# A change to a kernel

A Trainium2 kernel in raw Bass. Each change is traced through the code before it is run; then its result is given, and at the end why.

## The inputs

From the reference program:

~~~python
D_MODEL = 1024
BATCH = 1
SEQ = 512
DEPTH = 1
DEC_BATCH = 8
DEC_SEQ = 1
PAST_LEN = 4096
PAGE_SIZE = 128
CHUNK = 128
A_HEADS = 8
A_HEAD_DIM = D_MODEL // A_HEADS
A_WIDTH = A_HEADS * A_HEAD_DIM
B_HEAD_DIM = 64
B_HEADS = D_MODEL // B_HEAD_DIM
B_WIDTH = B_HEADS * B_HEAD_DIM
W_LORA = 64
A_LORA = 64
G_LORA = 128
SHIFT_WIDTH = 3 * B_WIDTH + W_LORA + A_LORA + G_LORA
OFF_U = 0
OFF_V = A_WIDTH
OFF_SHIFT = 2 * A_WIDTH
OFF_GATE_A = OFF_SHIFT + SHIFT_WIDTH
OFF_GATE_B = OFF_GATE_A + D_MODEL
IN_COLS = OFF_GATE_B + D_MODEL
N_GROUPS = 4
EXPERTS_PER_GROUP = 8
N_EXPERTS = N_GROUPS * EXPERTS_PER_GROUP
TOP_K = 2
D_EXPERT = 256
RMS_EPS = 1e-6
LN_EPS = 1e-5
GN_EPS = 64e-5
kernel_name = 'hybrid_sgu_rwkv7_hmoe_step'
~~~

The reference program's inputs, by name, type and shape:

~~~text
x_prompt: float32 [1, 512, 1024]
x_sample: float32 [8, 1, 1024]
state_wkv: float32 [1, 8, 16, 64, 64]
state_shift: float32 [1, 8, 3328]
norm_mix_w: float32 [1, 1024]
w_in: float32 [1, 1024, 7424]
sgu_ln_w: float32 [1, 8, 128]
sgu_ln_b: float32 [1, 8, 128]
sgu_w_s: float32 [1, 8, 128, 128]
sgu_b: float32 [1, 8, 128]
rwkv_mu: float32 [1, 3328]
w_lora_up: float32 [1, 64, 1024]
w_bias: float32 [1, 1024]
a_lora_up: float32 [1, 64, 1024]
a_bias: float32 [1, 1024]
g_lora_up: float32 [1, 128, 1024]
k_k: float32 [1, 1024]
k_a: float32 [1, 1024]
r_k: float32 [1, 16, 64]
lnx_w: float32 [1, 16, 64]
lnx_b: float32 [1, 16, 64]
proj_a: float32 [1, 1024, 1024]
proj_b: float32 [1, 1024, 1024]
w_out: float32 [1, 1024, 1024]
norm_ffn_w: float32 [1, 1024]
router_group: float32 [1, 1024, 4]
router_group_bias: float32 [1, 4]
router_expert: float32 [1, 1024, 32]
router_expert_bias: float32 [1, 32]
moe_w_gate: float32 [1, 32, 1024, 256]
moe_w_up: float32 [1, 32, 1024, 256]
moe_w_down: float32 [1, 32, 256, 1024]
norm_final_w: float32 [1024]
~~~

## The kernel

This version passes the check below. Parts that the changes do not touch are left out, as marked.

~~~python
import math
from contextlib import ExitStack
import concourse.bass as bass
from concourse import mybir
F32 = mybir.dt.float32
I32 = mybir.dt.int32
ALU = mybir.AluOpType
ACT = mybir.ActivationFunctionType
AX = mybir.AxisListType
P = 128
D = 1024
NK = D // P
TP = 512
TS = 8
T = TP + TS
# ... lines 16 to 24 left out
OFF_V = D
OFF_SHIFT = 2 * D
SHIFT = 3 * D + 256
NSH = SHIFT // P
OFF_GA = OFF_SHIFT + SHIFT
OFF_GB = OFF_GA + D
NE = 32
# ... lines 32 to 39 stand in the diff
VEC = {name: (n * NP, NSH if name == "rwkv_mu" else NP) for n, name in enumerate(VEC_NAMES)}
NVEC = (len(VEC_NAMES) - 1) * NP + NSH
class Steps:
    def __init__(self, eng, sem, base=0):
        self.eng, self.sem, self.n, self.base = eng, sem, 0, base
    def did(self, ins):
        ins.then_inc(self.sem, 1)
        self.n += 1
    def wait(self):
        self.eng.wait_ge(self.sem, self.base + self.n)
# ... lines 50 to 58 left out
    for _ in range(3):
        step.did(eng.tensor_tensor(t, y, y, ALU.mult))
        step.wait()
        step.did(eng.scalar_tensor_tensor(out=t, in0=t, scalar=-0.5, in1=x, op0=ALU.mult, op1=ALU.mult))
        step.wait()
        step.did(eng.scalar_tensor_tensor(out=y, in0=t, scalar=1.5, in1=y, op0=ALU.add, op1=ALU.mult))
# ... lines 65 to 70 left out
    start, rows = VEC[name]
    return m.vecs[:, start:start + rows]
def open_phase(nc):
    ctx, sems = ExitStack(), []
    def sem(name):
        sems.append(nc.alloc_semaphore(name))
        return sems[-1]
# ... lines 78 to 81 left out
    return ctx, (lambda n, s, d=F32: ctx.enter_context(nc.sbuf_tensor(n, s, d))), \
        (lambda n, s, d=F32: ctx.enter_context(nc.psum_tensor(n, s, d))), sem
def constants(eng, m, step, s_ident):
    def select(view, op, base, pattern, cm, fill):
        step.wait()
        step.did(eng.affine_select(out=view, in_=view, compare_op=op, fill=fill, base=base,
                                   pattern=pattern, channel_multiplier=cm))
# ... lines 89 to 97 left out
    eng.sem_inc(s_ident, 1)
# ... lines 99 to 102 left out
    for half in range(2):
        rows = m.causal[HD * half:HD * (half + 1), :]
# ... lines 105 to 117 left out
def phase_tokens(nc, m, a):
    ctx, sb, ps, sem = open_phase(nc)
    with ctx:
        x = sb("x_tok", [P, NT + 1, D])
        sq = sb("x_sq", [P, D])
        rows = sb("vec_rows", [P, P])
# ... lines 124 to 126 left out
        half = sb("x_half", [P, NT + 1])
# ... lines 128 to 130 left out
        s_x = [sem(f"t_x{j}") for j in range(NT + 1)]
# ... lines 132 to 135 left out
        block = ctx.enter_context(nc.Block())
        @block.gpsimd
        def _(eng):
            constants(eng, m, Steps(eng, s_const), s_ident)
        @block.sync
        def _(eng):
            for j in range(NT):
                eng.dma_start(x[:, j, :], a["x_prompt"][0, j * P:(j + 1) * P, :]).then_inc(s_x[j], 16)
            eng.dma_start(x[0:TS, NT, :], a["x_sample"][:, 0, :]).then_inc(s_x[NT], 16)
        @block.scalar
        def _(eng):
            for name, (start, n) in VEC.items():
                ap = m.flat[name]
                eng.dma_start(rows[start:start + n, :], ap.rearrange("(r c) -> r c", c=P)).then_inc(s_vec, 16)
            eng.dma_start(shift_rows[:, :], a["state_shift"][0]).then_inc(s_shift, 16)
            eng.wait_ge(s_zero, 1)
            for j in range(NT + 1):
                n = P if j < NT else TS
                eng.wait_ge(s_x[j], 16)
                if j:
                    eng.wait_ge(s_sq, j)
                eng.activation(sq[0:n, :], x[0:n, j, :], ACT.Square, accum_out=ms[0:n, j:j + 1]).then_inc(s_sq, 1)
        @block.vector
        def _(eng):
# ... lines 160 to 165 left out
            eng.tensor_scalar(ms[:, :], ms[:, :], 1.0 / D, RMS_EPS, ALU.mult, ALU.add).then_inc(s_ms, 1)
# ... lines 167 to 180 left out
        def _(eng):
            eng.wait_ge(s_ident, 1)
            eng.wait_ge(s_vec, 16 * len(VEC))
            eng.transpose(psv[:, 0:NVEC], rows[0:NVEC, :], m.ident[0:NVEC, 0:NVEC]).then_inc(s_vt, 1)
# ... lines 185 to 188 left out
            for j in range(NT + 1):
                n = P if j < NT else TS
                eng.wait_ge(s_scaled, j + 1)
                for h in range(2):
                    if j >= 2:
                        eng.wait_ge(s_xe, 2 * (j - 2) + h + 1)
                    for k in range(4):
                        kk = 4 * h + k
# ... lines 197 to 203 left out
    step.did(eng.scalar_tensor_tensor(out=out, in0=diff[:, :], scalar=mu, in1=cols[:, 1:T + 1],
                                      op0=ALU.mult, op1=ALU.add))
# ... lines 206 to 214 left out
def phase_lora_inputs(nc, m, a):
    ctx, sb, ps, sem = open_phase(nc)
    with ctx:
# ... lines 218 to 227 left out
        s_p, s_e, s_step, s_xs, s_t = (sem("l_" + n) for n in ("p", "e", "step", "xs", "t"))
        block = ctx.enter_context(nc.Block())
        @block.sync
        def _(eng):
            for n in range(2):
                at = OFF_SHIFT + 3 * D + n * P
                eng.dma_start(w[:, n], w_cols(a["w_in"], slice(at, at + P))).then_inc(s_w[n], 16)
            eng.dma_start(ws[:, :, :], a["sgu_w_s"][0].rearrange("h t s -> t h s")).then_inc(s_ws, 16)
        @block.gpsimd
        def _(eng):
            eng.wait_ge(s_ws, 16)
            eng.affine_select(out=ws[:, :, :], in_=ws[:, :, :], compare_op=ALU.is_ge, fill=0.0, base=0,
                              pattern=[[0, NP], [-1, P]], channel_multiplier=1).then_inc(s_wm, 1)
        @block.tensor
        def _(eng):
            for n in range(2):
                eng.wait_ge(s_w[n], 16)
                project(eng, psp[:, n], w[:, n], m.xT).then_inc(s_p, 1)
            eng.wait_ge(s_wm, 1)
            for h in range(NP):
                last = eng.transpose(psw[:, h // 4, (h % 4) * P:(h % 4 + 1) * P], ws[:, h, :], m.ident[:, :])
            last.then_inc(s_wt, 1)
            eng.wait_ge(s_we, 1)
            eng.matmul(ps0[:, 0:NP], m.ones[0:1, :], m.wst[0:1, :, 0], start=True, stop=True).then_inc(s_wt, 1)
        @block.scalar
        def _(eng):
            for n in range(2):
                eng.wait_ge(s_p, n + 1)
                eng.activation(split(cols[:, n, 1:T + 1]), halves(psp[:, n]), ACT.Copy).then_inc(s_e, 1)
            eng.wait_ge(s_xs, 1)
            eng.activation(m.lora_in[0:HD, :], xs[0:HD, 0, :], ACT.Tanh)
            eng.activation(m.lora_in[HD:P, :], xs[HD:P, 0, :], ACT.Copy)
            eng.wait_ge(s_xs, 2)
            eng.activation(m.gate_in[:, :], xs[:, 1, :], ACT.Tanh, scale=0.5).then_inc(s_t, 1)
# ... lines 262 to 283 left out
    ctx, sb, ps, sem = open_phase(nc)
# ... lines 285 to 307 left out
        block = ctx.enter_context(nc.Block())
# ... lines 309 to 442 left out
def phase_chunks(nc, m, a):
    ctx, sb, ps, sem = open_phase(nc)
    with ctx:
# ... lines 446 to 454 left out
        X = sb("ck_X", [P, NP, P])
# ... lines 456 to 464 left out
        s_eo, s_tb, s_nt, s_w, s_xz, s_rhs, s_u, s_y, s_s = \
# ... lines 466 to 469 left out
        block = ctx.enter_context(nc.Block())
# ... lines 471 to 726 left out
        def _(eng):
            eng.wait_ge(s_sto, G)
            eng.dma_start(a["new_wkv_prompt"][0, 0].rearrange("(n e) i j -> i n e j", e=2),
                          sto[:, :, :].rearrange("i n (e j) -> i n e j", e=2)).then_inc(s_out, 16)
            eng.wait_ge(s_out, 16)
def phase_sample_vectors(nc, m, a):
    ctx, sb, ps, sem = open_phase(nc)
    with ctx:
        tok = sb("sv_tok", [TS, 6, D])
        sh = sb("sv_sh", [3 * NSH, 3, P])
        pst = ps("sv_ps", [P, 6, 512])
        psh = ps("sv_psh", [P, 512])
        s_w, s_t, s_e, s_h, s_he, s_out, s_q = (sem("v_" + n) for n in ("w", "t", "e", "h", "he", "out", "q"))
        block = ctx.enter_context(nc.Block())
        @block.scalar
        def _(eng):
            eng.activation(m.lw_sample[:, :, :], m.lw_sample[:, :, :], ACT.Exp).then_inc(s_w, 1)
            for n in range(6):
                eng.wait_ge(s_t, n + 1)
                eng.activation(tok[:, n, :].rearrange("b (h c) -> b h c", h=2), pst[0:TS, 2 * (n % 3):2 * (n % 3) + 2, :],
                               ACT.Copy).then_inc(s_e, 1)
# ... lines 748 to 762 left out
        def _(eng):
            eng.wait_ge(s_h, 1)
            eng.tensor_copy(sh[:, :, :], psh[0:3 * NSH, 0:3 * P].rearrange("r (n c) -> r n c", n=3)).then_inc(s_he, 1)
        @block.sync
        def _(eng):
            eng.wait_ge(s_he, 1)
            eng.dma_start(a["new_shift_prompt"][0, 0].rearrange("(c p) -> c p", p=P), sh[0:NSH, 0, :]).then_inc(s_out, 16)
            eng.dma_start(a["new_shift_sample"][0, 0:2].rearrange("t (c p) -> (t c) p", p=P), sh[NSH:3 * NSH, 0, :]).then_inc(s_out, 16)
            for n in range(1, 3):
                eng.dma_start(a["new_shift_sample"][0, 3 * n - 1:3 * n + 2].rearrange("t (c p) -> (t c) p", p=P), sh[:, n, :])\
                   .then_inc(s_out, 16)
            eng.wait_ge(s_e, 6)
            eng.dma_start(m.d_sample.rearrange("n b c -> b n c"), tok[:, :, :]).then_inc(s_q, 16)
            eng.wait_ge(s_q, 16)
            eng.dma_start(m.sv[:, :, :], m.d_sample.rearrange("n b (h j) -> (b h) n j", j=HD)).then_inc(m.s_sv, 16)
            eng.wait_ge(s_out, 64)
def phase_gating(nc, m, a):
    ctx, sb, ps, sem = open_phase(nc)
    with ctx:
# ... lines 782 to 786 left out
        gu = sb("uv_gu", [P, T])
# ... lines 788 to 793 left out
        half = sb("uv_half", [P, NT + 1])
        pause = sb("uv_pause", [P, 1])
        gate = sb("uv_gate", [P, T])
# ... lines 797 to 802 left out
        pst = ps("uv_pst", [P, 512])
# ... lines 804 to 813 left out
        block = ctx.enter_context(nc.Block())
# ... lines 815 to 954 left out
        def _(eng):
# ... lines 956 to 959 left out
            r, wd, k, v, aa, b = (m.sv[:, n, :] for n in range(6))
# ... lines 961 to 981 left out
            eng.sem_inc(s_sdone, 1)
# ... lines 983 to 985 left out
            eng.sem_inc(s_y, 1)
def load_merge(eng, m, a, slot, c):
    for n, src in enumerate((w_cols(a["w_in"], bass.ds(c * P + OFF_GA, P)), w_cols(a["w_in"], bass.ds(c * P + OFF_GB, P)),
                             w_cols(a["proj_a"], bass.ds(c * P, P)), w_cols(a["proj_b"], bass.ds(c * P, P)))):
        eng.dma_start(m.w_merge[:, slot, n], src).then_inc(m.s_merge[slot], 16)
def phase_head_norm(nc, m, a):
    ctx, sb, ps, sem = open_phase(nc)
    with ctx:
# ... lines 994 to 997 left out
        psg = ps("hn_psg", [P, 2, 512])
        s_w = [sem("h_w0"), sem("h_w1")]
        (s_m, s_g, s_v, s_yc, s_sq, s_var, s_gate) = \
            (sem("h_" + n) for n in ("m", "g", "v", "yc", "sq", "var", "gate"))
        block = ctx.enter_context(nc.Block())
        @block.sync
        def _(eng):
            def load(slot, p):
                eng.dma_start(gl[:, slot, :], a["g_lora_up"][0, :, bass.ds(p * P, P)]).then_inc(s_w[slot], 16)
            for slot in range(2):
                load(slot, slot)
            for slot in range(2):
                load_merge(eng, m, a, slot, slot)
            with eng.Fori(1, NP // 2) as i:
                for slot in range(2):
                    eng.wait_ge(s_g, i * 2 + (slot - 1))
                    load(slot, i * 2 + slot)
        @block.tensor
        def _(eng):
            with eng.Fori(0, NP // 2) as i:
# ... lines 1018 to 1024 left out
                for x in range(2):
                    p = i * 2 + x
                    eng.wait_ge(s_w[x], i * 16 + 16)
                    eng.wait_ge(s_gate, p + 1)
# ... lines 1029 to 1039 left out
        def _(eng):
            eng.sem_inc(s_gate, 1)
            with eng.Fori(0, NP // 2) as i:
                for x in range(2):
                    p = i * 2 + x
                    eng.wait_ge(s_yc, p + 2)
                    eng.activation(sq[:, x, :], m.yb[:, bass.ds(p, 1), :].rearrange("p a t -> p (a t)"), ACT.Square)\
                       .then_inc(s_sq, 1)
                    eng.wait_ge(s_g, p + 1)
                    eng.activation(split(m.og[:, bass.ds(p, 1), :].rearrange("p a t -> p (a t)")), halves(psg), ACT.Copy)\
                       .then_inc(s_gate, 1)
        @block.vector
        def _(eng):
            for s in (s_yc, s_var):
                eng.sem_inc(s, 1)
# ... lines 1055 to 1067 left out
def phase_merge(nc, m, a):
    ctx, sb, ps, sem = open_phase(nc)
    with ctx:
# ... lines 1071 to 1076 left out
        s_g, s_t, s_mg, s_yb, s_step, s_ln, s_rs = (sem("m_" + n) for n in ("g", "t", "mg", "yb", "step", "ln", "rs"))
        block = ctx.enter_context(nc.Block())
        @block.sync
        def _(eng):
            eng.dma_start(m.w_out_lo, a["w_out"][0, 0:NK // 2 * P].rearrange("(k p) c -> p k c", p=P)).then_inc(m.s_w_out, 16)
            with eng.Fori(1, NP // 2) as i:
                for slot in range(2):
                    eng.wait_ge(s_p[3], i * 2 + (slot - 1))
                    load_merge(eng, m, a, slot, i * 2 + slot)
        @block.tensor
        def _(eng):
            with eng.Fori(0, NP // 2) as i:
                for x in range(2):
                    c = i * 2 + x
                    eng.wait_ge(s_w[x], i * 64 + 64)
                    for n, src in enumerate((m.xT, m.xT, m.ya, m.yb)):
                        if n < 2:
                            eng.wait_ge(s_g, c * 2 + n + 1)
                        else:
                            eng.wait_ge(s_t, c * 2 + n - 1)
                        if n == 3:
                            eng.wait_ge(s_yb, NP)
                        project(eng, psn[n], w[:, x, n], src).then_inc(s_p[n], 1)
        @block.scalar
        def _(eng):
            eng.sem_inc(s_g, 2)
# ... lines 1103 to 1109 left out
            with eng.Fori(0, NP // 2) as i:
                for x in range(2):
                    c = i * 2 + x
                    for n in range(2):
                        eng.wait_ge(s_p[n], c + 1)
                        eng.wait_ge(s_t, c * 2 + n + 1)
                        eng.activation(split(g[:, n, :]), halves(psn[n]), ACT.Sigmoid).then_inc(s_g, 1)
        @block.vector
        def _(eng):
            eng.sem_inc(s_t, 2)
            for h in range(2):
                eng.wait_ge(s_rs, h + 1)
                with eng.Fori(h * NP // 2, (h + 1) * NP // 2) as p:
# ... lines 1123 to 1133 left out
                    eng.scalar_tensor_tensor(out=at(m.yb), in0=at(m.yb), scalar=col("lnx_b"), in1=at(m.og),
                                             op0=ALU.add, op1=ALU.mult).then_inc(s_yb, 1)
            with eng.Fori(0, NP // 2) as i:
                for x in range(2):
                    c = i * 2 + x
                    for n in range(2):
                        eng.wait_ge(s_g, c * 2 + n + 3)
                        eng.wait_ge(s_p[2 + n], c + 1)
                        eng.tensor_tensor(split(t[:, n, :]), halves(psn[2 + n]), split(g[:, n, :]), ALU.mult).then_inc(s_t, 1)
                    eng.wait_ge(s_t, c * 2 + 4)
# ... lines 1144 to 1146 left out
def load_gate_up(eng, m, a, x, expert):
    for n, src in enumerate((a["moe_w_gate"], a["moe_w_up"])):
        eng.dma_start(m.wgu[x][:, :, n * DE:(n + 1) * DE],
                      src[0, bass.ds(expert, 1)].rearrange("a (k p) f -> p (a k) f", p=P)).then_inc(m.s_gate_up[x], 16)
# ... lines 1151 to 1153 left out
def phase_residual(nc, m, a):
    ctx, sb, ps, sem = open_phase(nc)
    with ctx:
        x2 = sb("rs_x2", [P, NT + 1, D])
        w_hi = sb("rs_w", [P, NK // 2, D])
        rt = sb("rs_rt", [P, NK, NG + NE])
        rb = sb("rs_rb", [P, NG + NE])
        gf = sb("rs_gf", [P, D])
        xn = sb("rs_xn", [P, 2, D])
        xnT = sb("rs_xnT", [P, NK, T])
# ... lines 1164 to 1170 stand in the diff
        s_x = [sem(f"o_in{j}") for j in range(NT + 1)]
        s_tok = [sem(f"o_tok{n}") for n in range(2)]
        (s_w, s_rt, s_o, s_x2, s_sq, s_ms, s_xn, s_t, s_te, s_r, s_lg, s_zero, s_fill, s_tab, s_step) = \
            (sem("o_" + n) for n in ("w", "rt", "o", "x2", "sq", "ms", "xn", "t", "te", "r", "lg",
                                     "zero", "fill", "tab", "step"))
        rows = [P] * NT + [TS]
        block = ctx.enter_context(nc.Block())
        @block.sync
        def _(eng):
            eng.dma_start(w_hi[:, :, :], a["w_out"][0, NK // 2 * P:D].rearrange("(k p) c -> p k c", p=P)).then_inc(s_w, 16)
            for j in range(NT):
                eng.dma_start(x2[:, j, :], a["x_prompt"][0, j * P:(j + 1) * P, :]).then_inc(s_x[j], 16)
            eng.dma_start(x2[0:TS, NT, :], a["x_sample"][:, 0, :]).then_inc(s_x[NT], 16)
            eng.dma_start(gf[:, :], a["norm_ffn_w"].partition_broadcast(P).rearrange("p l d -> p (l d)")).then_inc(s_rt, 16)
            eng.dma_start(rt[:, :, 0:NG], a["router_group"][0].rearrange("(k p) c -> p k c", p=P)).then_inc(s_rt, 16)
            eng.dma_start(rt[:, :, NG:NG + NE], a["router_expert"][0].rearrange("(k p) c -> p k c", p=P)).then_inc(s_rt, 16)
# ... lines 1187 to 1195 left out
            eng.dma_start(m.d_table.rearrange("(p n) c -> p (n c)", p=P), fill[:, :]).then_inc(s_tab, 16)
            for j, n in enumerate(rows):
                eng.wait_ge(s_xn, j + 1)
                eng.dma_start(m.d_tok[j * P:j * P + n, :], xn[0:n, j % 2, :]).then_inc(s_tok[j % 2], 16)
# ... lines 1200 to 1206 left out
        def _(eng):
            eng.memset(fill[:, :], NOBODY).then_inc(s_fill, 1)
        @block.tensor
        def _(eng):
# ... lines 1211 to 1222 left out
            def turn(j, n):
                eng.wait_ge(s_xn, j + 1)
                for h in range(2):
                    if j:
                        eng.wait_ge(s_te, 2 * (j - 1) + h + 1)
                    for k in range(4):
                        last = eng.transpose(pst[:, h, k * n:(k + 1) * n], xn[0:n, j % 2, (4 * h + k) * P:(4 * h + k + 1) * P],
                                             m.ident[0:n, 0:n])
                    last.then_inc(s_t, 1)
# ... lines 1232 to 1238 left out
            for j, n in enumerate(rows):
                eng.wait_ge(s_te, 2 * j + 2)
# ... lines 1241 to 1245 left out
        def _(eng):
            eng.wait_ge(s_zero, 1)
            for j, n in enumerate(rows):
                eng.wait_ge(s_x2, j + 1)
                if j >= 2:
                    eng.wait_ge(s_t, 2 * (j - 1))
                    eng.wait_ge(s_tok[j % 2], 16 * (j // 2))
                eng.activation(xn[0:n, j % 2, :], x2[0:n, j, :], ACT.Square, accum_out=ms[0:n, j:j + 1]).then_inc(s_sq, 1)
        @block.vector
        def _(eng):
# ... lines 1256 to 1258 left out
            def add(j, n):
                eng.wait_ge(s_x[j], 16)
# ... lines 1261 to 1263 left out
            def evacuate(j, n):
                for h in range(2):
                    eng.wait_ge(s_t, 2 * j + h + 1)
                    eng.tensor_copy(xnT[:, 4 * h:4 * h + 4, j * P:j * P + n],
                                    pst[:, h, 0:4 * n].rearrange("p (k t) -> p k t", t=n)).then_inc(s_te, 1)
            eng.wait_ge(s_rt, 80)
            for j, n in enumerate(rows):
# ... lines 1271 to 1273 left out
                eng.tensor_scalar(ms[:, col], ms[:, col], 1.0 / D, RMS_EPS, ALU.mult, ALU.add).then_inc(s_ms, 1)
# ... lines 1275 to 1286 left out
def phase_route(nc, m, a):
    ctx, sb, ps, sem = open_phase(nc)
    NTT = NT + 1
    with ctx:
        mx = sb("ro_mx", [P, NTT])
# ... lines 1292 to 1298 left out
        le = sb("ro_le", [P, NTT, EG])
        e_oh = sb("ro_eoh", [P, 2, NTT, EG])
        top = sb("ro_top", [P, 2, NTT])
        oh = sb("ro_oh", [P, 2, NTT, NE])
        member = sb("ro_member", [P, NTT, NE])
        base = sb("ro_base", [P, NE])
        slot = sb("ro_slot", [P, NTT, NE])
# ... lines 1306 to 1335 stand in the diff
                out = psr[0:n, j * NE:(j + 1) * NE]
                for i in range(j):
                    eng.matmul(out, m.ones[:, 0:n], member[:, i, :], start=(i == 0), stop=False)
                eng.matmul(out, m.below[0:n, 0:n], member[0:n, j, :], start=(j == 0), stop=True)
# ... lines 1340 to 1352 stand in the diff
                step.did(ins)
                step.wait()
            def first_max(src, width, best, out, scratch):
                full = [P, NTT, width]
                do(eng.tensor_reduce(best, src, AX.X, ALU.max))
                do(eng.tensor_tensor(scratch, src, best.unsqueeze(2).to_broadcast(full), ALU.is_ge))
                do(eng.tensor_tensor(scratch, scratch, pr[:, EG - width:EG].unsqueeze(1).to_broadcast(full), ALU.mult))
                do(eng.tensor_reduce(mx[:, :], scratch, AX.X, ALU.max))
                do(eng.tensor_tensor(out, scratch, mx[:, :].unsqueeze(2).to_broadcast(full), ALU.is_equal))
            eng.wait_ge(s_io, 1)
            gl = m.logits[:, :, 0:NG]
            first_max(gl, NG, pg[:, :], g_oh[:, :, :], q4[:, :, :])
            eng.tensor_tensor(gx[:, :, :], gl, pg[:, :].unsqueeze(2).to_broadcast([P, NTT, NG]), ALU.subtract).then_inc(s_d, 1)
# ... lines 1366 to 1377 left out
            eng.sem_inc(s_e, 1)
# ... lines 1379 to 1385 left out
            eng.sem_inc(s_m, 1)
            eng.wait_ge(s_x, 2)
            do(eng.tensor_reduce(pg[:, :], gx[:, :, :], AX.X, ALU.add))
            do(eng.scalar_tensor_tensor(out=pg[:, :], in0=top[:, 1, :], scalar=1.0, in1=pg[:, :], op0=ALU.add, op1=ALU.mult))
            do(eng.reciprocal(m.weight[:, 0, :], pg[:, :]))
            do(eng.tensor_tensor(m.weight[:, 1, :], m.weight[:, 0, :], top[:, 1, :], ALU.mult))
            eng.wait_ge(s_pc, 1)
            rank = psr[:, 0:NTT * NE].rearrange("p (t e) -> p t e", e=NE)
# ... lines 1394 to 1404 stand in the diff
                do(eng.tensor_tensor(over[:, :, :], slot[:, :, :], oh[:, c], ALU.mult))
# ... lines 1406 to 1442 stand in the diff
            eng.dma_start(m.gain[:, :], a["norm_final_w"].partition_broadcast(P)).then_inc(m.s_x2, 16)
# ... lines 1444 to 1595 stand in the diff
    with ctx:
        x2 = m.x2
        y = sb("fi_y", [P, NT + 1, 2, D])
        gf = m.gain
        ms = sb("fi_ms", [P, NT + 1])
        rstd = sb("fi_rstd", [P, NT + 1])
        half = sb("fi_half", [P, NT + 1])
        sq = sb("fi_sq", [P, 2, D])
        s_y = [sem(f"f_y{j}") for j in range(NT + 1)]
        s_x, s_sq, s_ms, s_rs, s_o, s_out, s_zero, s_step = \
            (sem("f_" + n) for n in ("x", "sq", "ms", "rs", "o", "out", "zero", "step"))
        rows = [P] * NT + [TS]
        block = ctx.enter_context(nc.Block())
# ... lines 1609 to 1615 stand in the diff
                eng.dma_start(dst, x2[0:n, j, :]).then_inc(s_out, 16)
            eng.wait_ge(s_out, 16 * (NT + 1))
        @block.vector
        def _(eng):
            step = Steps(eng, s_step)
            eng.memset(ms[:, :], 1.0).then_inc(s_zero, 1)
            eng.wait_ge(m.s_x2, 16 * (NT + 2))
            for j, n in enumerate(rows):
                eng.wait_ge(s_y[j], 16)
# ... lines 1625 to 1627 left out
                eng.scalar_tensor_tensor(out=x2[0:n, j, :], in0=y[0:n, j, 1, :], scalar=m.weight[0:n, 1, j:j + 1],
                                         in1=x2[0:n, j, :], op0=ALU.mult, op1=ALU.add).then_inc(s_x, 1)
            eng.wait_ge(s_sq, NT + 1)
            eng.tensor_scalar(ms[:, :], ms[:, :], 1.0 / D, RMS_EPS, ALU.mult, ALU.add).then_inc(s_ms, 1)
# ... lines 1632 to 1637 left out
        def _(eng):
            eng.wait_ge(s_zero, 1)
            for j, n in enumerate(rows):
                eng.wait_ge(s_x, j + 1)
                if j >= 2:
                    eng.wait_ge(s_sq, j - 1)
                eng.activation(sq[0:n, j % 2, :], x2[0:n, j, :], ACT.Square, accum_out=ms[0:n, j:j + 1]).then_inc(s_sq, 1)
# ... lines 1645 to 1652 left out
    pass
def build(nc, a):
    m = Memory()
    m.flat = {name: a[name].rearrange("l h d -> (l h d)" if name in ("r_k", "lnx_w", "lnx_b") else "l d -> (l d)")
              for name in VEC_NAMES}
    m.d_sample = nc.dram_tensor("d_sample", (6, TS, D), F32, kind="Internal").ap()
# ... lines 1659 to 1666 stand in the diff
    whole, sb = scope()
    with whole:
        m.s_sv = whole.enter_context(nc.semaphore("s_sv"))
        m.s_merge = [whole.enter_context(nc.semaphore(f"s_merge{x}")) for x in range(2)]
        m.s_x2 = whole.enter_context(nc.semaphore("s_x2"))
        m.s_w_out = whole.enter_context(nc.semaphore("s_w_out"))
        m.s_gate_up = [whole.enter_context(nc.semaphore(f"s_gate_up{x}")) for x in range(XG)]
        m.s_down = [whole.enter_context(nc.semaphore(f"s_down{x}")) for x in range(XG)]
        m.ident, m.headones, m.causal, m.below, m.ones, m.level1t = \
            (sb(n, [P, P]) for n in ("ident", "headones", "causal", "below", "ones", "level1t"))
        m.levels = sb("levels", [P, 1 + len(LEVELS), P])
        m.vecs = sb("vecs", [P, NVEC])
        m.shift_prev = sb("shift_prev", [P, NSH, TS])
        m.shift_last = sb("shift_last", [P, TS + 1, NSH])
        m.half_bias = sb("half_bias", [P, 2, NP])
        m.lw_sample = sb("lw_sample", [P, NP, TS])
# ... lines 1683 to 1688 stand in the diff
            m.gate_in = sb("gate_in", [P, T])
            m.sv = sb("sv", [P, 6, HD])
            m.wst = sb("wst", [P, NP, P])
            m.w00 = sb("w00", [P, NP])
            wide = [sb(n, [P, NK * T]) for n in ("xT", "bonus_all", "r_all")]
            m.xT, m.bonus, m.r = (t.rearrange("p (k t) -> p k t", t=T) for t in wide)
            m.w_out_lo = wide[2][:, 0:NK // 2 * D].rearrange("p (k c) -> p k c", c=D)
# ... lines 1696 to 1705 left out
            late, sb = scope()
            with late:
                m.mg = sb("mg", [P, NP, T])
                branches, sb = scope()
                m.ya = sb("ya", [P, NP, T])
                state, sb = scope()
                with state:
                    m.S = sb("S", [P, HD, HD])
                    phase_gating(nc, m, a)
                m.yb, m.og = (branches.enter_context(nc.sbuf_tensor(n, [P, NP, T], F32)) for n in ("yb", "og"))
# ... lines 1716 to 1719 left out
                m.wd = late.enter_context(nc.sbuf_tensor("wd", [P, XG, DE // P, D], F32))
                m.wgu.append(late.enter_context(nc.sbuf_tensor("wgu_last", [P, NK, 2 * DE], F32)))
# ... lines 1722 to 1741 left out
~~~

## The check

Each version is built for the chip and then run in the instruction-level simulator with its race detector on. The run must end, and the outputs must be finite and agree with the reference within bounds. A version can fail by a data race, a semaphore race, a deadlock, NaN or inf, wrong values, a read of memory that it has not written, or a refusal by the build. The simulator fills memory that was never written with NaN and refuses most reads of bytes that still belong to an earlier tile.

## Change 1, to the kernel above

~~~diff
--- before.py
+++ after.py
@@ -32,8 +32,12 @@
 NG = 4
 EG = NE // NG
 DE = 256
-CAP = P
-ROUNDS = -(-T // CAP)
+CAP = P // 2
+XG = 4
+EXTRA = 2 * T // CAP
+BLOCKS = NE + EXTRA
+PASSES_MAX = BLOCKS // XG
+LISTS = BLOCKS + XG
 DECAY = -math.exp(-0.5)
 RMS_EPS, LN_EPS, GN_EPS = 1e-6, 1e-5, 64e-5
 VEC_NAMES = ("norm_mix_w", "w_bias", "a_bias", "k_k", "k_a", "r_k", "lnx_w", "lnx_b", "norm_ffn_w", "rwkv_mu")
@@ -1164,7 +1168,7 @@
         ms = sb("rs_ms", [P, NT + 1])
         rstd = sb("rs_rstd", [P, NT + 1])
         half = sb("rs_half", [P, NT + 1])
-        fill = sb("rs_fill", [P, 2 * (ROUNDS + 1) * NE * CAP // P], I32)
+        fill = sb("rs_fill", [P, 4 * LISTS * CAP // P], I32)
         pso = [ps(f"rs_pso{n}", [P, 2, 512]) for n in range(2)]
         pst = ps("rs_pst", [P, 2, 512])
         psr = ps("rs_psr", [P, 512])
@@ -1306,30 +1310,41 @@
         over = sb("ro_over", [P, NTT, NE])
         ssum = sb("ro_ssum", [P, 2, NTT])
         pos = sb("ro_pos", [P, 2, NTT], I32)
-        value = sb("ro_value", [P, 2, NTT, 2], I32)
-        cnt = sb("ro_cnt", [P, 2])
+        value = sb("ro_value", [P, 2, NTT, 4], I32)
+        total = sb("ro_total", [P, 1], I32)
+        block = sb("ro_block", [P, NTT, NE], I32)
+        need = sb("ro_need", [P, NE], I32)
+        extra = sb("ro_extra", [P, NE])
+        end = sb("ro_end", [P, NE])
+        late = sb("ro_late", [P, NE])
+        nth = sb("ro_nth", [P, EXTRA])
+        past = sb("ro_past", [P, EXTRA, NE])
+        owner = sb("ro_owner", [P, EXTRA])
         psr = ps("ro_ps", [P, 512])
         psc = ps("ro_psc", [P, 512])
         (s_step, s_io, s_d, s_x, s_m, s_pc, s_val, s_pos, s_sc, s_e) = \
             (sem("g_" + n) for n in ("step", "io", "d", "x", "m", "pc", "val", "pos", "sc", "e"))
         rows = [P] * NT + [TS]
-        block = ctx.enter_context(nc.Block())
-        @block.gpsimd
+        code = ctx.enter_context(nc.Block())
+        @code.gpsimd
         def _(eng):
             for n in range(EG):
                 eng.memset(pr[:, n:n + 1], float(EG - n))
-            eng.iota(base[:, :], [[CAP, NE]], base=0, channel_multiplier=0, allow_small_or_imprecise_dtypes=True).then_inc(s_io, 1)
+            eng.iota(nth[:, :], [[1, EXTRA]], base=0, channel_multiplier=0, allow_small_or_imprecise_dtypes=True)
+            eng.iota(m.block_expert[:, 0:NE], [[1, NE]], base=0, channel_multiplier=0)
+            eng.iota(base[:, :], [[1, NE]], base=0, channel_multiplier=0, allow_small_or_imprecise_dtypes=True).then_inc(s_io, 1)
             for c in range(2):
-                for n in range(2):
-                    eng.iota(value[:, c, :, n], [[P, NTT]], base=n * c * T, channel_multiplier=1).then_inc(s_val, 1)
+                eng.iota(value[:, c, :, 0], [[P, NTT]], base=0, channel_multiplier=1).then_inc(s_val, 1)
+                for n in range(3):
+                    eng.iota(value[:, c, :, 1 + n], [[2 * P, NTT]], base=2 * c * T + n % 2, channel_multiplier=2).then_inc(s_val, 1)
             eng.wait_ge(s_pos, 1)
-            eng.wait_ge(s_val, 4)
+            eng.wait_ge(s_val, 8)
             for j, n in enumerate(rows):
                 for c in range(2):
                     eng.indirect_dma_start(out=m.d_table, out_offset=bass.IndirectOffsetOnAxis(ap=pos[0:n, c, j:j + 1], axis=0),
                                            in_=value[0:n, c, j, :], in_offset=None).then_inc(s_sc, 16)
             eng.wait_ge(s_sc, 16 * 2 * NTT)
-        @block.tensor
+        @code.tensor
         def _(eng):
             eng.wait_ge(s_m, 1)
             for j, n in enumerate(rows):
@@ -1340,13 +1355,13 @@
             for j, n in enumerate(rows):
                 last = eng.matmul(psc[:, 0:NE], m.ones[0:n, :], member[0:n, j, :], start=(j == 0), stop=(j == NT))
             last.then_inc(s_pc, 1)
-        @block.scalar
+        @code.scalar
         def _(eng):
             eng.wait_ge(s_d, 1)
             eng.activation(gx[:, :, :], gx[:, :, :], ACT.Exp).then_inc(s_x, 1)
             eng.wait_ge(s_e, 1)
             eng.activation(top[:, 1, :], top[:, 1, :], ACT.Exp).then_inc(s_x, 1)
-        @block.vector
+        @code.vector
         def _(eng):
             step = Steps(eng, s_step)
             def do(ins):
@@ -1394,11 +1409,20 @@
             do(eng.memset(slot[:, :, :], 0.0))
             do(eng.tensor_copy(slot[:, 0:NT, :], rank[:, 0:NT, :]))
             do(eng.tensor_copy(slot[0:TS, NT, :], rank[0:TS, NT, :]))
-            do(eng.tensor_scalar(over[:, :, :], slot[:, :, :], float(CAP), None, ALU.is_ge))
-            for n in range(2, ROUNDS):
-                do(eng.scalar_tensor_tensor(out=over[:, :, :], in0=slot[:, :, :], scalar=float(n * CAP), in1=over[:, :, :],
-                                            op0=ALU.is_ge, op1=ALU.add))
-            do(eng.scalar_tensor_tensor(out=slot[:, :, :], in0=over[:, :, :], scalar=float((NE - 1) * CAP), in1=slot[:, :, :],
+            do(eng.tensor_copy(block[:, :, :], slot[:, :, :]))
+            do(eng.tensor_scalar(block[:, :, :], block[:, :, :], CAP.bit_length() - 1, None, ALU.logical_shift_right))
+            do(eng.tensor_scalar(need[:, :], psc[:, 0:NE], float(CAP - 1), None, ALU.add))
+            do(eng.tensor_scalar(need[:, :], need[:, :], CAP.bit_length() - 1, None, ALU.logical_shift_right))
+            do(eng.tensor_scalar(extra[:, :], need[:, :], -1.0, 0.0, ALU.add, ALU.max))
+            do(eng.tensor_tensor_scan(end[:, :], m.ones[:, 0:NE], extra[:, :], 0.0, ALU.mult, ALU.add))
+            do(eng.scalar_tensor_tensor(out=late[:, :], in0=end[:, :], scalar=float(NE - 1), in1=extra[:, :],
+                                        op0=ALU.add, op1=ALU.subtract))
+            do(eng.tensor_tensor(late[:, :], late[:, :], base[:, :], ALU.subtract))
+            do(eng.tensor_scalar(over[:, :, :], block[:, :, :], 1.0, None, ALU.min))
+            do(eng.tensor_tensor(over[:, :, :], over[:, :, :], late[:, :].unsqueeze(1).to_broadcast([P, NTT, NE]), ALU.mult))
+            do(eng.scalar_tensor_tensor(out=slot[:, :, :], in0=slot[:, :, :], scalar=float(LISTS), in1=over[:, :, :],
+                                        op0=ALU.mult, op1=ALU.add))
+            do(eng.scalar_tensor_tensor(out=slot[:, :, :], in0=block[:, :, :], scalar=float(1 - CAP * LISTS), in1=slot[:, :, :],
                                         op0=ALU.mult, op1=ALU.add))
             do(eng.tensor_tensor(slot[:, :, :], slot[:, :, :], base[:, :].unsqueeze(1).to_broadcast([P, NTT, NE]), ALU.add))
             for c in range(2):
@@ -1406,37 +1430,41 @@
                 do(eng.tensor_reduce(ssum[:, c, :], over[:, :, :], AX.X, ALU.add))
             do(eng.tensor_copy(pos[:, :, :], ssum[:, :, :]))
             eng.sem_inc(s_pos, 1)
-            do(eng.tensor_reduce(cnt[:, 0:1], psc[:, 0:NE], AX.X, ALU.max))
-            do(eng.memset(cnt[:, 1:2], float(NE // XG)))
-            for n in range(1, ROUNDS):
-                do(eng.tensor_scalar(mx[:, 0:1], cnt[:, 0:1], float(n * CAP), float(NE // XG), ALU.is_gt, ALU.mult))
-                do(eng.tensor_tensor(cnt[:, 1:2], cnt[:, 1:2], mx[:, 0:1], ALU.add))
-            do(eng.tensor_copy(m.passes[:, 0:1], cnt[:, 1:2]))
-            do(eng.tensor_scalar(cnt[:, 1:2], cnt[:, 1:2], float(XG) / NE, None, ALU.mult))
-            do(eng.tensor_copy(m.passes[:, 1:2], cnt[:, 1:2]))
-XG = 4
+            do(eng.tensor_tensor(past[:, :, :], end[:, :].unsqueeze(1).to_broadcast([P, EXTRA, NE]),
+                                 nth[:, :].unsqueeze(2).to_broadcast([P, EXTRA, NE]), ALU.is_le))
+            do(eng.tensor_reduce(owner[:, :], past[:, :, :], AX.X, ALU.add))
+            do(eng.tensor_scalar(m.block_expert[:, NE:BLOCKS], owner[:, :], float(NE - 1), None, ALU.min))
+            do(eng.tensor_scalar(total[:, :], end[:, NE - 1:NE], float(NE + XG - 1), None, ALU.add))
+            do(eng.tensor_scalar(m.passes[:, 0:1], total[:, :], XG.bit_length() - 1, None, ALU.logical_shift_right))
 def phase_experts(nc, m, a):
     ctx, sb, ps, sem = open_phase(nc)
     with ctx:
-        idx = sb("ex_idx", [P, 2, XG, 2], I32)
-        xg = sb("ex_xg", [P, XG, D])
+        idx_all = sb("ex_idx_all", [P, LISTS, 4], I32)
+        gidx_all = sb("ex_gidx_all", [P, LISTS // 2], I32)
+        sidx_all = sb("ex_sidx_all", [P, LISTS], I32)
+        gidx = sb("ex_gidx", [P, XG // 2], I32)
+        sidx = sb("ex_sidx", [P, XG], I32)
+        xg = sb("ex_xg", [P, XG // 2, D])
         xgT = sb("ex_xgT", [P, 2, NK, P])
-        sg = sb("ex_sg", [P, 2, DE])
-        hT = sb("ex_hT", [P, 2, DE // P, P])
-        yo = sb("ex_yo", [P, 2, D])
+        sg = sb("ex_sg", [P, 2, P])
+        hT = sb("ex_hT", [P, 2, DE // P, CAP])
+        yo = sb("ex_yo", [P, 2, D // 2])
         pst = ps("ex_pst", [P, 2, 512])
         psg = [ps(f"ex_psg{n}", [P, 512]) for n in range(2)]
         psh = ps("ex_psh", [P, 512])
-        psd = ps("ex_psd", [P, 2, 512])
-        s_x = [sem(f"e_x{n}") for n in range(XG)]
+        psd = [ps(f"ex_psd{n}", [P, 512]) for n in range(2)]
+        s_x = [sem(f"e_x{n}") for n in range(XG // 2)]
         s_y = [sem(f"e_y{n}") for n in range(2)]
-        (s_idx, s_t, s_te, s_gu, s_sg, s_h, s_ht, s_hte, s_d, s_ya, s_yb, s_xz, s_gate) = \
-            (sem("e_" + n) for n in ("idx", "t", "te", "gu", "sg", "h", "ht", "hte", "d", "ya", "yb", "xz", "gate"))
+        (s_idx, s_t, s_te, s_gu, s_sg, s_h, s_ht, s_hte, s_d, s_yo, s_xz, s_list, s_now, s_gate) = \
+            (sem("e_" + n) for n in ("idx", "t", "te", "gu", "sg", "h", "ht", "hte", "d", "yo", "xz", "list", "now", "gate"))
+        halves_of = (slice(0, CAP), slice(CAP, P))
         block = ctx.enter_context(nc.Block())
         def passes(eng):
-            return eng.value_load(m.passes[0:1, 0:1], min_val=NE // XG, max_val=ROUNDS * NE // XG)
+            return eng.value_load(m.passes[0:1, 0:1], min_val=NE // XG, max_val=PASSES_MAX)
         @block.sync
         def _(eng):
+            for rows in halves_of:
+                eng.dma_start(idx_all[rows, :, :], m.d_table.rearrange("(s n) c -> s n c", s=CAP)).then_inc(s_idx, 16)
             for j in range(NT + 1):
                 r = P if j < NT else TS
                 eng.dma_start(m.x2[0:r, j, :], m.d_x2[j * P:j * P + r, :]).then_inc(m.s_x2, 16)
@@ -1444,152 +1472,155 @@
             n = passes(eng)
             with eng.Fori(1, n) as q:
                 for x in range(XG):
-                    e = (q % (NE // XG)) * XG + x
+                    e = eng.value_load(m.block_expert[0:1, bass.ds(q * XG + x, 1)], min_val=0, max_val=NE - 1)
                     eng.wait_ge(s_gu, q * XG + (x + 1))
                     load_gate_up(eng, m, a, x, e)
                     eng.wait_ge(s_d, q * XG + (x + 1))
                     load_down(eng, m, a, x, e)
         @block.gpsimd
         def _(eng):
-            def list_of(n, buf):
-                eng.dma_start(idx[:, buf], m.d_table[bass.ds(n * (XG * CAP), XG * CAP), :].rearrange("(x s) c -> s x c", s=CAP))\
-                   .then_inc(s_idx, 16)
-            def gather(buf, x):
-                eng.indirect_dma_start(out=xg[:, x, :], out_offset=None, in_=m.d_tok,
-                                       in_offset=bass.IndirectOffsetOnAxis(ap=idx[:, buf, x, 0:1], axis=0),
-                                       bounds_check=T - 1, oob_is_err=False).then_inc(s_x[x], 16)
+            def gather(j):
+                eng.indirect_dma_start(out=xg[:, j, :], out_offset=None, in_=m.d_tok,
+                                       in_offset=bass.IndirectOffsetOnAxis(ap=gidx[:, j:j + 1], axis=0),
+                                       bounds_check=T - 1, oob_is_err=False).then_inc(s_x[j], 16)
             n = passes(eng)
-            list_of(0, 0)
             eng.wait_ge(s_xz, 1)
             for x in range(2):
                 eng.dma_start(yo[0:1, x, 0:P], m.ident[0:1, :]).then_inc(s_y[x], 16)
-            eng.wait_ge(s_idx, 16)
-            for x in range(XG):
-                gather(0, x)
-            with eng.Fori(0, n, 2) as q:
-                for buf in range(2):
-                    for x in range(2):
-                        eng.wait_ge(s_y[x], q * (8 * XG) + (buf * 8 * XG + 16))
-                    list_of(q + (buf + 1), 1 - buf)
-                    for x in range(XG):
-                        k = q * XG + (buf * XG + x)
-                        eng.wait_ge(s_ya, k + 2)
-                        eng.wait_ge(s_yb, k + 2)
+            eng.wait_ge(s_idx, 32)
+            for half, rows in enumerate(halves_of):
+                eng.tensor_copy(gidx[rows, :], idx_all[rows, half:half + XG:2, 0]).then_inc(s_now, 1)
+            eng.wait_ge(s_now, 2)
+            for j in range(XG // 2):
+                gather(j)
+            for half, rows in enumerate(halves_of):
+                eng.tensor_copy(gidx_all[rows, :], idx_all[rows, half::2, 0]).then_inc(s_list, 1)
+                eng.tensor_copy(sidx_all[rows, :], idx_all[rows, :, 1 + half]).then_inc(s_list, 1)
+            eng.wait_ge(s_list, 4)
+            with eng.Fori(0, n) as q:
+                for x in range(2):
+                    eng.wait_ge(s_y[x], q * 32 + 16)
+                for j in range(XG // 2):
+                    eng.wait_ge(s_x[j], q * 16 + 16)
+                eng.tensor_copy(gidx[:, :], gidx_all[:, bass.ds(q * 2 + 2, 2)]).then_inc(s_now, 1)
+                eng.tensor_copy(sidx[:, :], sidx_all[:, bass.ds(q * XG, XG)]).then_inc(s_now, 1)
+                eng.wait_ge(s_now, q * 2 + 4)
+                for j in range(XG // 2):
+                    eng.wait_ge(s_t, q * 2 + (j + 1))
+                    eng.sem_inc(s_gate, 1)
+                    gather(j)
+                    for x in (2 * j, 2 * j + 1):
+                        eng.wait_ge(s_yo, q * XG + (x + 3))
                         eng.sem_inc(s_gate, 1)
-                        eng.indirect_dma_start(out=m.d_y2, out_offset=bass.IndirectOffsetOnAxis(ap=idx[:, buf, x, 1:2], axis=0),
-                                               in_=yo[:, x % 2, :], in_offset=None, bounds_check=2 * T - 1, oob_is_err=False)\
+                        eng.indirect_dma_start(out=m.d_y2, out_offset=bass.IndirectOffsetOnAxis(ap=sidx[:, x:x + 1], axis=0),
+                                               in_=yo[:, x % 2, :], in_offset=None, bounds_check=4 * T - 1, oob_is_err=False)\
                            .then_inc(s_y[x % 2], 16)
-                        if x == 0:
-                            eng.wait_ge(s_idx, q * 16 + (buf + 2) * 16)
-                            eng.sem_inc(s_gate, 1)
-                        gather(1 - buf, x)
-            for x in range(XG):
-                eng.wait_ge(s_x[x], n * 16 + 16)
+            for j in range(XG // 2):
+                eng.wait_ge(s_x[j], n * 16 + 16)
             for x in range(2):
-                eng.wait_ge(s_y[x], n * (8 * XG) + 16)
+                eng.wait_ge(s_y[x], n * 32 + 16)
         @block.tensor
         def _(eng):
             eng.sem_inc(s_gu, XG)
             eng.sem_inc(s_d, XG)
             n = passes(eng)
-            def turn(q, x):
-                eng.wait_ge(s_x[x], q * 16 + 16)
-                eng.wait_ge(s_te, (q * XG + x) * 2 + 2)
+            def turn(q, j):
+                eng.wait_ge(s_x[j], q * 16 + 16)
+                eng.wait_ge(s_te, q * 4 + (2 * j + 2))
                 for kk in range(NK):
-                    last = eng.transpose(pst[:, kk // 4, (kk % 4) * P:(kk % 4 + 1) * P], xg[:, x, kk * P:(kk + 1) * P],
+                    last = eng.transpose(pst[:, kk // 4, (kk % 4) * P:(kk % 4 + 1) * P], xg[:, j, kk * P:(kk + 1) * P],
                                          m.ident[:, :])
                 last.then_inc(s_t, 1)
             turn(0, 0)
             with eng.Fori(0, n) as q:
                 def gate_up(x):
                     k = q * XG + x
-                    eng.wait_ge(s_te, k * 2 + 4)
+                    if x % 2 == 0:
+                        eng.wait_ge(s_te, q * 4 + (x + 4))
                     eng.wait_ge(m.s_gate_up[x], q * 32 + 32)
                     eng.wait_ge(s_h, k + 1)
+                    w = m.wgu[x].rearrange("p k (n h f) -> p k n h f", n=2, h=2)
                     for kk in range(NK):
-                        last = eng.matmul(psg[x % 2][:, :], xgT[:, x % 2, kk, :], m.wgu[x][:, kk, :],
-                                          start=(kk == 0), stop=(kk == NK - 1))
+                        for h, rows in enumerate(halves_of):
+                            last = eng.matmul(psg[x % 2][rows, 0:DE].rearrange("s (n f) -> s n f", n=2),
+                                              xgT[:, x // 2, kk, halves_of[x % 2]], w[:, kk, :, h, :],
+                                              start=(kk == 0), stop=(kk == NK - 1))
                     last.then_inc(s_gu, 1)
                 def turn_h(x):
                     k = q * XG + x
                     eng.wait_ge(s_h, k + 3)
                     eng.wait_ge(s_hte, k + 1)
-                    for kk in range(DE // P):
-                        last = eng.transpose(psh[:, kk * P:(kk + 1) * P], sg[:, x % 2, kk * P:(kk + 1) * P], m.ident[:, :])
-                    last.then_inc(s_ht, 1)
+                    eng.transpose(psh[:, 0:P], sg[:, x % 2, :], m.ident[:, :]).then_inc(s_ht, 1)
                 def down(x):
                     k = q * XG + x
                     eng.wait_ge(s_hte, k + 2)
                     eng.wait_ge(m.s_down[x], q * 16 + 16)
-                    eng.wait_ge(s_ya, k + 1)
-                    eng.wait_ge(s_yb, k + 1)
-                    for h in range(2):
-                        for kk in range(DE // P):
-                            last = eng.matmul(psd[:, h, :], hT[:, x % 2, kk, :], m.wd[:, x, kk, h * 512:(h + 1) * 512],
+                    eng.wait_ge(s_yo, k + 1)
+                    for kk in range(DE // P):
+                        for h, rows in enumerate(halves_of):
+                            last = eng.matmul(psd[x % 2][rows, :], hT[:, x % 2, kk, :], m.wd[:, x, kk, h * 512:(h + 1) * 512],
                                               start=(kk == 0), stop=(kk == DE // P - 1))
                     last.then_inc(s_d, 1)
-                for x in range(XG):
-                    gate_up(x)
-                    if x < XG - 1:
-                        turn(q, x + 1)
-                    if x:
-                        down(x - 1)
-                    turn_h(x)
+                gate_up(0)
+                turn(q, 1)
+                turn_h(0)
+                gate_up(1)
+                down(0)
+                turn_h(1)
+                gate_up(2)
                 turn(q + 1, 0)
-                down(XG - 1)
+                down(1)
+                turn_h(2)
+                gate_up(3)
+                down(2)
+                turn_h(3)
+                down(3)
         @block.scalar
         def _(eng):
             eng.sem_inc(s_te, 1)
             eng.sem_inc(s_hte, 1)
-            eng.sem_inc(s_ya, 1)
             n = passes(eng)
-            def rows(q, x):
-                eng.wait_ge(s_t, q * XG + (x + 1))
-                eng.activation(xgT[:, x % 2, 0:4, :], pst[:, 0, :].rearrange("p (k s) -> p k s", s=P), ACT.Copy).then_inc(s_te, 1)
+            def rows(q, j):
+                eng.wait_ge(s_t, q * 2 + (j + 1))
+                eng.activation(xgT[:, j, 0:4, :], pst[:, 0, :].rearrange("p (k s) -> p k s", s=P), ACT.Copy).then_inc(s_te, 1)
+            rows(0, 0)
+            with eng.Fori(0, n) as q:
+                for x in range(XG):
+                    k = q * XG + x
+                    eng.wait_ge(s_gu, k + (XG + 1))
+                    eng.activation(sg[:, x % 2, :], psg[x % 2][:, 0:P], ACT.Silu).then_inc(s_sg, 1)
+                    if x == 0:
+                        rows(q, 1)
+                    if x == 2:
+                        rows(q + 1, 0)
+                    eng.wait_ge(s_ht, k + 1)
+                    eng.activation(hT[:, x % 2, :, :], psh[:, 0:P].rearrange("p (k s) -> p k s", s=CAP), ACT.Copy).then_inc(s_hte, 1)
+        @block.vector
+        def _(eng):
+            eng.sem_inc(s_te, 1)
+            eng.sem_inc(s_h, 2)
+            eng.sem_inc(s_yo, 2)
+            eng.memset(xg[:, :, :], 0.0).then_inc(s_xz, 1)
+            n = passes(eng)
+            def rows(q, j):
+                eng.wait_ge(s_t, q * 2 + (j + 1))
+                eng.tensor_copy(xgT[:, j, 4:8, :], pst[:, 1, :].rearrange("p (k s) -> p k s", s=P)).then_inc(s_te, 1)
             rows(0, 0)
             with eng.Fori(0, n) as q:
                 def out(x):
                     k = q * XG + x
                     eng.wait_ge(s_d, k + (XG + 1))
-                    eng.wait_ge(s_y[x % 2], q * (8 * XG) + (x // 2 + 1) * 16)
-                    eng.activation(yo[:, x % 2, 0:512], psd[:, 0, :], ACT.Copy).then_inc(s_ya, 1)
+                    eng.wait_ge(s_y[x % 2], q * 32 + (x // 2 + 1) * 16)
+                    eng.tensor_copy(yo[:, x % 2, :], psd[x % 2][:, :]).then_inc(s_yo, 1)
                 for x in range(XG):
-                    k = q * XG + x
-                    eng.wait_ge(s_gu, k + (XG + 1))
-                    eng.activation(sg[:, x % 2, :], psg[x % 2][:, 0:DE], ACT.Silu).then_inc(s_sg, 1)
-                    if x < XG - 1:
-                        rows(q, x + 1)
+                    eng.wait_ge(s_sg, q * XG + (x + 1))
+                    eng.tensor_tensor(sg[:, x % 2, :], psg[x % 2][:, P:2 * P], sg[:, x % 2, :], ALU.mult).then_inc(s_h, 1)
+                    if x == 0:
+                        rows(q, 1)
+                    if x == 2:
+                        rows(q + 1, 0)
                     if x:
                         out(x - 1)
-                    eng.wait_ge(s_ht, k + 1)
-                    eng.activation(hT[:, x % 2], psh[:, 0:DE].rearrange("p (k s) -> p k s", s=P), ACT.Copy).then_inc(s_hte, 1)
-                rows(q + 1, 0)
-                out(XG - 1)
-        @block.vector
-        def _(eng):
-            eng.sem_inc(s_te, 1)
-            eng.sem_inc(s_h, 2)
-            eng.sem_inc(s_yb, 1)
-            eng.memset(xg[:, :, :], 0.0).then_inc(s_xz, 1)
-            n = passes(eng)
-            def rows(q, x):
-                eng.wait_ge(s_t, q * XG + (x + 1))
-                eng.tensor_copy(xgT[:, x % 2, 4:8, :], pst[:, 1, :].rearrange("p (k s) -> p k s", s=P)).then_inc(s_te, 1)
-            rows(0, 0)
-            with eng.Fori(0, n) as q:
-                def out(x):
-                    k = q * XG + x
-                    eng.wait_ge(s_d, k + (XG + 1))
-                    eng.wait_ge(s_y[x % 2], q * (8 * XG) + (x // 2 + 1) * 16)
-                    eng.tensor_copy(yo[:, x % 2, 512:D], psd[:, 1, :]).then_inc(s_yb, 1)
-                for x in range(XG):
-                    eng.wait_ge(s_sg, q * XG + (x + 1))
-                    eng.tensor_tensor(sg[:, x % 2, :], psg[x % 2][:, DE:2 * DE], sg[:, x % 2, :], ALU.mult).then_inc(s_h, 1)
-                    if x < XG - 1:
-                        rows(q, x + 1)
-                    if x:
-                        out(x - 1)
-                rows(q + 1, 0)
                 out(XG - 1)
 def phase_final(nc, m, a):
     ctx, sb, ps, sem = open_phase(nc)
@@ -1609,7 +1640,7 @@
         @block.sync
         def _(eng):
             for j, n in enumerate(rows):
-                eng.dma_start(y[0:n, j], m.d_y2.rearrange("(c t) d -> t c d", c=2)[j * P:j * P + n]).then_inc(s_y[j], 16)
+                eng.dma_start(y[0:n, j], m.d_y2.rearrange("(c t h) d -> t c (h d)", c=2, h=2)[j * P:j * P + n]).then_inc(s_y[j], 16)
             for j, n in enumerate(rows):
                 eng.wait_ge(s_o, j + 1)
                 dst = a["y_prompt"][0, j * P:(j + 1) * P, :] if j < NT else a["y_sample"][:, 0, :]
@@ -1659,8 +1690,8 @@
     m.d_y = nc.dram_tensor("d_y", (TS, D), F32, kind="Internal").ap()
     m.d_tok = nc.dram_tensor("d_tok", (T, D), F32, kind="Internal").ap()
     m.d_x2 = nc.dram_tensor("d_x2", (T, D), F32, kind="Internal").ap()
-    m.d_table = nc.dram_tensor("d_table", ((ROUNDS + 1) * NE * CAP, 2), I32, kind="Internal").ap()
-    m.d_y2 = nc.dram_tensor("d_y2", (2 * T, D), F32, kind="Internal").ap()
+    m.d_table = nc.dram_tensor("d_table", (LISTS * CAP, 4), I32, kind="Internal").ap()
+    m.d_y2 = nc.dram_tensor("d_y2", (4 * T, D // 2), F32, kind="Internal").ap()
     def scope():
         ctx = ExitStack()
         return ctx, lambda name, shape, dt=F32: ctx.enter_context(nc.sbuf_tensor(name, shape, dt))
@@ -1683,6 +1714,7 @@
         m.logits = sb("logits", [P, NT + 1, NG + NE])
         m.weight = sb("weight", [P, 2, NT + 1])
         m.passes = sb("passes", [P, 2], I32)
+        m.block_expert = sb("block_expert", [P, BLOCKS], I32)
         mixer, sb = scope()
         with mixer:
             m.lora_in = sb("lora_in", [P, T])
~~~

### Trace

1. Hunks in diff order.
 - Constants: CAP=64, XG=4, EXTRA=1040//64=16, BLOCKS=48, PASSES_MAX=12, LISTS=52. ROUNDS is gone.
 - `fill`: 4·52·64/128=104 words per partition.
 - Route tiles: `value` is four wide; `block`, `need`, `extra`, `end`, `late`, `nth`, `past`, `owner`, `total` are new; `cnt` goes; the Block is renamed `code`.
 - Route gpsimd: new iotas, `s_val` to 8.
 - Route vector: new position arithmetic, `m.block_expert`, `m.passes`.
 - Experts: index tiles, 64-row blocks, paired gathers, PSUM split by partition half, all counts of `s_x s_y s_t s_te s_yo s_now s_list`.
 - Final: `d_y2` viewed as (c t h).
 - Build: `d_table` (3328,4), `d_y2` (2080,512), `block_expert` [P,48].

2. Space. Residual `fill` shrinks from 1536 to 416 bytes. The expert tiles shrink (`xg` 16384 to 8192, `yo` 8192 to 4096, new index tiles about 1.2 KB). Route grows by about 3 KB in a phase of small tiles. `block_expert` adds 192 bytes everywhere; the full total cannot be formed from the printed lines. Expert PSUM is pst 2 + psg 2 + psh 1 + psd 2 = 7 banks.

3. Table shape. `fill` is [128,104]; `d_table.rearrange("(p n) c -> p (n c)", p=P)` has n=26, c=4, hence 104. These match, so every table word is initialised.

4. Is the position right? Let rank r, b=r>>6. `slot = r*52 + min(b,1)*late`, then `block*(1-3328)` is added, then `base`=e. For b=0: r·52+e, block e. For b≥1: `late` = end+31−extra−e, so the result is (r−64b)·52 + 32 + (b−1) + (end−extra). With r=70 and a first overflowing expert (end=extra=1): 6·52+32. The largest is 63·52+47=3323 < 3328. All values are far below 2^24, so fp32 is exact. Non-members are masked by `oh`.

5. Integer operations. `block` and `need` are I32, written from fp32 whole numbers. The shift is by `CAP.bit_length()-1`=6, on int32 in and out, and the Trainium skill's vector-state page says logical shifts are exact on the raw 32-bit lane. `need`=(n+63)>>6. `extra`=max(need−1,0), so an empty expert gives 0. The scan with ones, mult, extra, add is a running sum; the builder's argument order is not printed elsewhere. It reads `m.ones`, a constant. `psc` is read behind `s_pc`.

6. Do the block owners fit? `past` counts experts with end ≤ n, which is the owner of extra block n; when n ≥ the total, 32 is cut to 31. The extras sum to at most floor(1040/64)=16=EXTRA. `total`=extra+35, >>2 gives 8 to 12, inside `min_val` and `max_val`. Column 1 of `passes` is now unwritten, but `value_load` takes only `0:1`. `block_expert[:, 0:NE]` comes from the iota before the `s_io` iota, the rest from vector; the sync engine reads it in the next phase, up to index 11·4+3=47.

7. Values. Each c gives 1+3 increments, in all 8, matching `wait_ge(s_val, 8)`. Columns are t, 2(cT+t), 2(cT+t)+1 and a padding copy. Column 1+half therefore names the right half-row of `d_y2`. NOBODY's definition is left out; it must exceed 2079 for the new bound, and the verdict does not guess at it.

8. Index loading. `idx_all[rows]` gets table row s·52+n at partition s, twice, with `s_idx` 32 awaited in full. `gidx` takes slices 0:4:2 and 1:5:2, that is blocks 0,2 on the lower half and 1,3 on the upper. `gidx_all` has 26 columns from each `half::2`. Copies increment `s_now` to 2 and `s_list` to 4, both awaited before readers, which also meets the GpSimd warning that successive instructions do not order the cores.

9. Can `gidx` or `sidx` be overwritten while a DMA reads it? On pass q the code waits `s_x[j]` ≥ 16q+16 (all gathers issued so far are q+1 each) and `s_y[x]` ≥ 32q+16 (dummy plus two scatters for each earlier pass). Then both copies, then `s_now` ≥ 2q+4. At q=11, `gidx_all` columns 24..25 are the last, `sidx_all` 44..47. No such overwrite is possible.

10. Two scatters share `s_y[0]`. Scatter x=2 waits `s_yo` ≥ 4q+5, hence out(2), which waited `s_y[0]` ≥ 32q+32, full landing of scatter 0. So only one is in flight and no partial count can satisfy a wait.

11. Turn and evacuation counts. `s_te` starts at 2 and each rows() adds 2. turn(q,j) waits 4q+2j+2: turn(0,0) at 2, turn(0,1) at 4, turn(1,0) at 6, always the whole sum so far. gate_up(0) waits 4q+4, gate_up(2) 4q+6, again before any later turn can add. rows(q+1,0) overwrites `xgT[:,0]` after `s_t` 2q+3; that transpose follows gate_up(0) and gate_up(1) on TensorE, whose matmuls complete in order. `xgT[:,1]` is likewise free after turn(q+1,1).

12. gather(j) rewrites `xg[:,j]` after `s_t` ≥ 2q+j+1, which is turn(q,j). The last pass gathers lists 4n..4n+3 ≤ 51, all empty, so the rows are skipped and old finite data (first zeros, by `s_xz`) remains. turn(n,0) waits 16n+16, met by n+1 gathers.

13. gate_up shapes. Output `psg[rows, 0:256]` viewed (64,2,128); stationary [128,64], moving `w[:, kk, :, h, :]` [128,2,128]. Gate stands in columns 0:128, up in 128:256, with partition (h,s). One transpose gives f by (h,s), so `hT[:, x%2, kk, :]` is [128,64], matching `wd` row block kk. Interleaved accumulation: two groups are open in one bank, starting at partitions 0 and 64. The PSUM page of the Trainium skill makes a clear cover only the written quadrants, and calls groups in different quadrants independent. The 64-row pieces fill whole quadrants 0,1 and 2,3. Sums survive. The same holds in `psd`.

14. Bank reuse. gate_up waits `s_h` ≥ k+1, so product k−2 is done, and Silu before it through `s_sg`. `psh` waits `s_hte` ≥ k+1, copy k−1. `psd` waits `s_yo` ≥ k+1, out(k−2). `sg` is rewritten by Silu k+2 after scalar saw `s_ht` k+2. `hT` at k follows turn_h(k), after down(k−2) on TensorE. `pst` is read by scalar in bank 0 and vector in bank 1 only.

15. Deadlock? Pass q on TensorE: gate_up0, turn(q,1), turn_h0, gate_up1, down0, turn_h1, gate_up2, turn(q+1,0), down1, turn_h2, gate_up3, down2, turn_h3, down3. Scalar: silu0, rows(q,1), hT0, silu1, hT1, silu2, rows(q+1,0), hT2, silu3, hT3. Vector: mul0, rows(q,1), mul1, out0, mul2, rows(q+1,0), out1, mul3, out2, out3. Each wait names an earlier item of this merged order. turn(q+1,0) needs gather 0 of pass q, which GpSimd issues after pass q−1's scatters and before waiting on any out of pass q. No cycle. Sync waits `s_gu` ≥ 4q+x+1, which is gate_up of k−4 with the 4 initial increments.

16. Final read: (h d) has strides 512 and 1, so it merges to 1024; all 2080 half-rows are written, since every (c,t) has a list entry in both halves.

17. Forecast: nothing printed fails. The riskiest new access is the rewrite of `gidx`/`sidx` in the loop, closed by `eng.wait_ge(s_x[j], q * 16 + 16)` and `eng.wait_ge(s_y[x], q * 32 + 16)`. What remains is the unseen NOBODY, the space total and builder acceptance of the scan and the in-loop `value_load`. A pass is expected.

Verdict before the run: it passes the check (chance of passing: 82 in 100).

### Result

The version failed with a data race.

~~~text
RaceCondition: Serialization hazard (Pool instruction with Q7 core 4 reading SBUF partitions 64-79 then Pool instruction with Q7 core 0 reading SBUF partitions 64-79): the earlier instruction completes at semaphore $113 >= 16 and engine Pool has only waited for $113 >= 0 when the current instruction issues; two Q7 cores both reading, or both writing, the same 16 SBUF partitions at the same time can corrupt data and hang the Pool engine (seen on trn2 hardware). Make the Pool engine wait for the earlier instruction's completion before it issues the current one.
Earlier instruction:
I-4175 :  PL DMACopy out=[dt.float32@ex_xg_set:[[2048, 128], [1, 1024]]] in=[dt.float32@d_tok_set:[[1024, 520], [1, 1024]], dt.int32@ex_gidx_set:[[2, 128], [1, 1]], R[Pool_val_519_4173]] queue=qPoolDynamic mode=Copy oob_is_err=False cce_op=AluOpType.bypass single_packet=False ant_dge_precooked=False  update:S[e_x0]+=16
Current instruction:
I-4181 :  PL TensorCopy out=[dt.int32@ex_gidx_all_set+1664:[[26, 64], [1, 26]]] in=[dt.int32@ex_idx_all_set+13316:[[208, 64], [8, 26]]]  update:S[e_list]++1
~~~

## Trying a fix

Both lines of the message are Pool instructions. I-4175, the gather into `ex_xg`, reads all 128 partitions of `ex_gidx`, so core 4 serves 64-79 and completion is `S[e_x0]` at 16. I-4181, the copy into `ex_gidx_all` with `rows` = 64:128, counts its cores from partition 64, so core 0 reads 64-79 of `ex_idx_all`. The change issues `gather(j)` for both j and then these half-height copies with no wait on `s_x`, hence $113 >= 0. Different tensors do not help: the shared partitions are the hazard. The next line, `sidx_all[rows, :]`, and gather 1 on `s_x[1]` have the same slip. The repair tried here is to await both gathers before the list copies. The first `gidx` copies precede all gathers, and the loop copies start at partition 0 and already wait.

~~~diff
--- before.py
+++ after.py
@@ -1494,4 +1494,6 @@
             for j in range(XG // 2):
                 gather(j)
+            for j in range(XG // 2):
+                eng.wait_ge(s_x[j], 16)
             for half, rows in enumerate(halves_of):
                 eng.tensor_copy(gidx_all[rows, :], idx_all[rows, half::2, 0]).then_inc(s_list, 1)
~~~

Each gather has its own semaphore and adds 16 before the loop, so both new waits are met in full, without help from another engine, and no count changes. The upper copies then issue only after both gathers complete. Loop accesses all begin at partition 0 and keep core and partition aligned. No tile is added. The remaining risk is a second fault in the expert loop, which may not have run: the split PSUM groups or the in-loop `value_load`. Chance of passing: 77 in 100.

The patched version passed the check.

The run confirms that waiting for both gathers removes the hazard and that nothing behind it fails; the patched version was not run on a chip. The patch cures the fault and keeps the whole change. It gives up the overlap of the first gathers with the four list copies. The two lower copies start at partition 0 and needed no such wait; the list copies, together with `eng.wait_ge(s_list, 4)`, could also stand before the gathers, which was not run.

## Why change 1 failed

The rule that decides the case comes from the message: two Q7 cores must not both read, or both write, the same 16 partitions at once, so the later Pool instruction must wait for the earlier one's completion. The Trainium skill's GPSIMD page supports its basis, since consecutive Pool instructions are no barrier between cores.

Before the change, Pool issued only DMAs in `phase_experts`, and each index operand there started at partition 0, so no compute copy divided the partitions differently. The hazard is real on trn2, where it can corrupt data and hang the Pool engine; that was not run.

The trace in hindsight. Step 8 went wrong. It said the copies' counts are "both awaited before readers, which also meets the GpSimd warning that successive instructions do not order the cores". That checked only who reads what the copies write. `eng.wait_ge(s_list, 4)` stands after the list copies and says nothing of the gathers still in flight before them. Pool's first wait on `s_x[j]`, the one quoted in step 9, is inside the loop and comes too late.

The step also did not work out which partitions each core takes. Setting the start of `halves_of[1]`, which is 64, beside the 0 at which `gidx[:, j:j + 1]` starts would have shown it. Step 17's "nothing printed fails" and the expected pass were therefore wrong, and its choice of the loop rewrite as riskiest passed over this place.

The table positions of step 4, the `s_te` counts of step 11 and the interleaved accumulation groups of step 13 hold.

To carry over. When work on partition halves is put on GpSimd, compare the start partition of each Pool operand, a gather's index list included, with that of earlier Pool instructions still in flight. Where different cores both read, or both write, the same 16 partitions, look for a wait on the earlier one's completion, even if the tensors differ.
